# Two transformer layers with SwiGLU FFNs and an RWKV, attention, convolution mixer

A Trainium2 kernel in raw Bass, and a series of changes to it. Each change is traced through the code, then its result is given.

The kernel runs DEPTH = 2 layers over T = 640 tokens; each layer has an FFN, a mixer and a second FFN. The sync engine loads weight blocks into RAW, the scalar engine rounds them into WSP[s][:, 0] and GPSIMD writes the remainder into WSP[s][:, 1], so the tensor engine forms each weight product, per chunk and token half, from three matmuls into PSUM. In the FFN the scalar engine writes the Silu of the gate into SGB, the vector engine multiplies it by the other half into HB, and the two engines split HB into HID. All five engines run their own instruction streams inside one block, with dynamic loops over layers and tiles. Named counting semaphores order them, many of them raised by one or two increments at start-up so that a threshold can be a constant plus the tile index.

## The inputs

The reference program's inputs, by name, type and shape:

~~~text
x_prompt: float32 [1, 512, 1024]
x_sample: float32 [8, 16, 1024]
cache_sb_k: float32 [2, 8, 128, 4, 64]
cache_sb_v: float32 [2, 8, 128, 4, 64]
state_wkv: float32 [2, 8, 4, 64, 64]
state_shift: float32 [2, 8, 896]
state_conv: float32 [2, 8, 2, 256]
state_pool: float32 [2, 8, 15, 256]
norm_g: float32 [2, 6, 1024]
ffn_w_gate: float32 [2, 2, 1024, 2816]
ffn_w_up: float32 [2, 2, 1024, 2816]
ffn_w_down: float32 [2, 2, 2816, 1024]
w_in: float32 [2, 1024, 2688]
w_out: float32 [2, 1024, 1024]
pool_w: float32 [2, 4, 64, 64]
pool_scale: float32 [2, 256]
rwkv_mu: float32 [2, 896]
rwkv_w0: float32 [2, 256]
rwkv_w2: float32 [2, 32, 256]
rwkv_a0: float32 [2, 256]
rwkv_a2: float32 [2, 32, 256]
rwkv_g2: float32 [2, 64, 256]
rwkv_k_k: float32 [2, 256]
rwkv_k_a: float32 [2, 256]
rwkv_r_k: float32 [2, 4, 64]
rwkv_ln_w: float32 [2, 256]
rwkv_ln_b: float32 [2, 256]
conv_w: float32 [2, 3, 256]
~~~

## The kernel

This version passes the check below. Parts that the changes do not touch are left out, as marked.

~~~python
import math
from contextlib import ExitStack
import concourse.bass as bass
from concourse import mybir
from concourse.alu_op_type import AluOpType as ALU
F32 = mybir.dt.float32
F32R = mybir.dt.float32r
ACT = mybir.ActivationFunctionType
P = 128
DEPTH, D, TP, NSTR, TS, PAST = 2, 1024, 512, 8, 16, 128
T = TP + NSTR * TS
TT = T // P
PT = TP // P
HALF = T // 2
DC = D // P
G = D // 4
GC = G // P
NH, HD = 4, 64
FF = 2816
FT = FF // P
RANKS = (32, 32, 64)
RWKV_IN = 3 * G + sum(RANKS)
RC = RWKV_IN // P
POOL_ST, CONV_W = 15, 3
PROJ = G + RWKV_IN + 6 * G
SLOTS = 8
CH = 64
NCH = P // CH
DECAY = math.exp(-0.5)
EPS, GN_EPS = 1e-6, 64e-5
W_RWKV = [8, 4, 5, 2, 3, 6, 7]
W_SB = [15, 16, 17, 18, 19, 20]
W_CONV = [9, 10, 11, 12, 13, 14]
W_POOL = [0, 1]
W_TILES = W_RWKV + W_SB + W_CONV + W_POOL
NW = len(W_TILES)
DOWN_CUTS = [(0, 8), (8, 15), (15, 22)]
FFN_BLOCKS = FT + len(DOWN_CUTS) * DC // 2
MIX_BLOCKS = [(NW + 1) // 2 + DC // 2, NW // 2 + DC // 2]
LAYER_BLOCKS = [2 * FFN_BLOCKS + m for m in MIX_BLOCKS]
VEC = {}
for _n, _c in (("norm_g", 6 * DC), ("pool_scale", GC), ("mu", RC), ("w0", GC), ("a0", GC), ("k_k", GC),
               ("k_a", GC), ("r_k", GC), ("ln_w", GC), ("ln_b", GC), ("conv_w", CONV_W * GC)):
    VEC[_n] = (sum(c for _, c in VEC.values()), _c)
NV = sum(c for _, c in VEC.values())
CON = {}
for _n, _c in (("ident", P), ("ones", P), ("headones", P), ("see_prompt", P), ("see_sample", P),
               ("reset", T), ("icnt", GC * 16), ("iw", GC),
               ("tri_prompt", 2 * P), ("tri_sample", 2 * P), ("level1", P), ("levels", 6 * P),
               ("rowmask", NSTR)):
    CON[_n] = (sum(c for _, c in CON.values()), _c)
NCON = sum(c for _, c in CON.values())
KEPT = CON["reset"][0]
def constants(np):
    t = np.zeros((P, NCON), np.float32)
    def put(name, a):
        at, n = CON[name]
        t[:, at:at + n] = a.reshape(P, n)
# ... lines 59 to 65 left out
    put("reset", np.tile(np.where(tok < TP, tok % CH != 0, (tok - TP) % TS != 0) * 1.0, (P, 1)))
# ... lines 67 to 76 left out
SAMPLE_LEVELS, PROMPT_LEVELS = 3, 5
UNITS = (PT + 1) * NH
def build(nc, io):
    es = ExitStack()
    with es:
        sems = {}
        def sem(name):
            if name not in sems:
                sems[name] = es.enter_context(nc.semaphore(name))
            return sems[name]
        def sb(name, shape, dt=F32, stack=es):
            return stack.enter_context(nc.sbuf_tensor(name, shape, dt))
        XT = sb("xT", [P, DC, T])
        RAW = [sb(f"w_raw{s}", [P, SLOTS, P]) for s in (0, 1)]
        WSP = [sb(f"w_split{s}", [P, 2, SLOTS, P], F32R) for s in (0, 1)]
        SCR = sb("scratch", [P, 2, T])
        ACC = sb("square_sums", [P, T])
        CONS = sb("consts", [P, KEPT])
        VROW = sb("vec_rows", [NV, P])
        LV = sb("layer_vecs", [P, NV])
        KA1 = sb("one_minus_k_a", [P, GC])
        COLS = sb("token_cols", [P, TT])
        EPSC = sb("eps_cols", [P, 3])
        SMALLW = sb("rank_weights", [P, G])
        scope = ExitStack()
        H = sb("h_split", [P, DC, 2, T], F32R, scope)
        scope.close()
        scope = ExitStack()
        Y = sb("y", [P, DC, T], stack=scope)
# ... lines 106 to 108 left out
        HID = sb("hidden_split", [P, FT, 2, T], F32R, scope)
        scope.close()
        scope = ExitStack()
        IO = sb("token_rows", [P, TT, D], stack=scope)
        scope.close()
        scope = ExitStack()
        YM = sb("y_mixer", [P, DC, T], stack=scope)
        scope.close()
        mix = ExitStack()
        XS = sb("xs", [P, RC, T], stack=mix)
        SBQ = sb("sb_qkv", [P, 6, T], stack=mix)
        CS = sb("decay_sum", [P, GC, T], stack=mix)
        CSP = sb("decay_sum_before", [P, GC, T], stack=mix)
        BA = sb("kk_a", [P, GC, T], stack=mix)
        KK = sb("kk", [P, GC, T], stack=mix)
        GA = sb("gate", [P, GC, T], stack=mix)
        BV = sb("bonus_v", [P, GC, T], stack=mix)
        scope = ExitStack()
        RWP = sb("rw_prompt", [P, RC, 1 + TP], stack=scope)
        RWS = sb("rw_sample", [P, RC, NSTR, 1 + TS], stack=scope)
        PBP = sb("pool_prompt", [P, GC, POOL_ST + TP], stack=scope)
        PBS = sb("pool_sample", [P, GC, NSTR, POOL_ST + TS], stack=scope)
        CV = sb("conv_in", [P, 6, T], stack=scope)
        ZP = sb("z_prompt", [P, GC, 2 + TP], stack=scope)
        ZS = sb("z_sample", [P, GC, NSTR, 2 + TS], stack=scope)
        RESET = sb("reset", [P, T], stack=scope)
        ICNT = sb("inv_counts", [P, GC, 16], stack=scope)
        IW = sb("inv_windows", [P, GC], stack=scope)
        scope.close()
        scope = ExitStack()
        VT = sb("v_rows", [P, TT, G], stack=scope)
        VC = sb("v_cache", [P, NSTR, G], stack=scope)
        KC = sb("k_cache", [P, NSTR, G], stack=scope)
        KCT = sb("k_cacheT", [P, GC, NSTR, PAST], stack=scope)
        QM = sb("q_masked", [P, GC, NSTR * (P + TS)], stack=scope)
        KE = sb("keep", [P, 2, TP + 8], stack=scope)
        AT = sb("attnT", [P, 2, 4, P], stack=scope)
        scope.close()
        scope = ExitStack()
        LTG = sb("beta_scores", [P, NH, 2, P], stack=scope)
        KTG = sb("kappa_scores", [P, NH, 2, P], stack=scope)
        X = sb("inv", [P, NH, P], stack=scope)
        XTR = sb("invT", [P, NH, P], stack=scope)
        NT = sb("level_blocks", [P, 2, NH, P], stack=scope)
        T1 = sb("level_product", [P, NH, P], stack=scope)
        AR = sb("alpha_rho_by_head", [P, 2, GC, 2, P], stack=scope)
        AF = sb("alpha", [P, GC, P], stack=scope)
        RF = sb("rho", [P, GC, P], stack=scope)
        BK = sb("beta_kappa", [P, 2, GC, P], stack=scope)
        TOK = sb("beta_kappa_v_rows", [P, 3, G], stack=scope)
        MVS = sb("mv", [P, G], stack=scope)
        RH = sb("rhs", [P, G], stack=scope)
        NU = sb("minus_u", [P, G], stack=scope)
        ST = sb("state_prompt", [P, GC, P], stack=scope)
        STS = sb("state_sample", [P, NSTR, GC, P], stack=scope)
        TRI = sb("triangles", [P, 2, P], stack=scope)
        LEV1 = sb("level1_mask", [P, P], stack=scope)
        LEV = sb("level_masks", [P, 6, P], stack=scope)
        ROWM = sb("row_masks", [P, NSTR], stack=scope)
        scope.close()
        mix.close()
        IDENT = CONS[:, CON["ident"][0]:CON["ident"][0] + P]
        ONES = CONS[:, CON["ones"][0]:CON["ones"][0] + P]
        HEADS = CONS[:, CON["headones"][0]:CON["headones"][0] + P]
        SEE = [CONS[:, CON[n][0]:CON[n][0] + P] for n in ("see_prompt", "see_sample")]
        PS = es.enter_context(nc.psum_tensor("ps", [P, 8, 512], F32))
        PSF = PS[:].rearrange("p b n -> p (b n)")
        def pset(q):
            return PS[:, 2 * q:2 * q + 2, 0:HALF]
        def halves(ap):
            return ap.rearrange("p (a n) -> p a n", a=2)
        def vec(name, c):
            return LV[:, VEC[name][0] + c:VEC[name][0] + c + 1]
        SGB, HB = SCR[:, 0, :], SCR[:, 1, :]
        SQR = [SCR[:, 0, :], ACC[:, :]]
        STIN = BV[:].rearrange("p g t -> p (g t)")[:, 0:RWKV_IN]
        STIN2 = KK[:].rearrange("p g t -> p (g t)")
        PW = BV[:].rearrange("p g t -> p (g t)")[:, RWKV_IN:RWKV_IN + 2 * P].rearrange("p (g n) -> p g n", g=2)
        CVF = CV[:].rearrange("p s t -> p (s t)")
        TAIL = SCR[:].rearrange("p s t -> p (s t)")
        OUTS = RWP[:].rearrange("p c t -> p (c t)")
        KT = SCR[:].rearrange("p s t -> p (s t)").rearrange("p (i n) -> p i n", i=TT)
        KCF = KC[:].rearrange("p b n -> p (b n)")
        SIG = KCF[:, 0:2 * TP].rearrange("p (s n) -> p s n", s=2)
        AW = KCF[:, 2 * TP:4 * TP].rearrange("p (s n) -> p s n", s=2)
        EXPS = SCR[:].rearrange("p s t -> p (s t)")[:, 0:3 * G].rearrange("p (k g n) -> p k g n", k=3, g=GC)
        BP = SCR[:].rearrange("p s t -> p (s t)")[:, 3 * G:5 * G].rearrange("p (k g n) -> p k g n", k=2, g=GC)
        SBF = SBQ[:].rearrange("p s t -> p (s t)")
        SN = SBF[:, 0:NSTR * G].rearrange("p (b g n) -> p b g n", b=NSTR, g=GC)
        NM = SBF[:, NSTR * G:NSTR * G + 2 * 512].rearrange("p (k b n) -> p k b n", k=2, b=NSTR)
        block = es.enter_context(nc.Block())
        def base(l, s, seg):
            return l * LAYER_BLOCKS[s] + (0, FFN_BLOCKS, FFN_BLOCKS + MIX_BLOCKS[s])[seg]
# ... lines 202 to 206 left out
        def _(sp):
            def load_block(s, k, src, n=SLOTS):
                sp.wait_ge(sem(f"hi_ready{s}"), k + 1)
                sp.wait_ge(sem(f"lo_ready{s}"), k + 1)
                sp.sem_inc(sem("slot_seen"), 1)
                sp.dma_start(RAW[s][:, 0:n, :], src).then_inc(sem(f"raw_loaded{s}"), 16)
            def load_ffn(l, f):
                k0, k1 = base(l, 0, 2 * f), base(l, 1, 2 * f)
                with sp.Fori(0, FT) as j:
                    load_block(0, k0 + j, w_gu_v[0][l, f, :, :, bass.ds(j * P, P)])
                    load_block(1, k1 + j, w_gu_v[1][l, f, :, :, bass.ds(j * P, P)])
                with sp.Fori(0, DC // 2) as i:
                    for m in (0, 1):
                        for b, (r0, r1) in enumerate(DOWN_CUTS):
                            q = m * 3 + b
                            load_block(q % 2, base(l, q % 2, 2 * f) + FT + i * 3 + q // 2,
                                       w_dn_v[l, f, :, r0:r1, bass.ds((i * 2 + m) * P, P)], r1 - r0)
            sp.dma_start(CONS[:], io["consts"][:, 0:KEPT]).then_inc(sem("consts_loaded"), 16)
# ... lines 225 to 227 left out
            with sp.Fori(0, DEPTH) as l:
# ... lines 229 to 244 left out
                for t, w in enumerate(W_TILES):
                    load_block(t % 2, (k0, k1)[t % 2] + t // 2, w_in_v[l, :, :, w * P:(w + 1) * P])
                    if t == 1:
                        sp.wait_ge(sem("y_added"), 1 + (l * 3 + 1) * DC)
                        sp.dma_start(STIN[0:NSTR, :], io["state_shift"][l]).then_inc(sem("state_loaded"), 16)
                        sp.dma_start(STIN2[0:2 * NSTR, 0:G], io["state_conv"][l].rearrange("b t n -> (b t) n")).then_inc(sem("state_loaded"), 16)
# ... lines 251 to 312 left out
        def _(pool):
            def low(s, k):
                pool.wait_ge(sem(f"hi_ready{s}"), k + 2)
                nc.gpsimd.tensor_tensor(WSP[s][:, 1], RAW[s][:], WSP[s][:, 0].bitcast(F32), ALU.subtract).then_inc(sem(f"lo_ready{s}"), 1)
            for s in (0, 1):
                pool.sem_inc(sem(f"lo_ready{s}"), 1)
            with pool.Fori(0, DEPTH) as l:
                with pool.Fori(0, FFN_BLOCKS) as b:
# ... lines 321 to 333 left out
        def _(act):
            A = nc.scalar.activation
            def round_weights(s, k):
                act.wait_ge(sem(f"raw_loaded{s}"), 16 * (k + 1))
                act.wait_ge(sem(f"block_used{s}"), k)
                A(WSP[s][:, 0], RAW[s][:], ACT.Copy).then_inc(sem(f"hi_ready{s}"), 1)
            def after_block(s, k):
                act.wait_ge(sem(f"block_used{s}"), k + 1)
                round_weights(s, k + 1)
            def prenorm(p):
                for c in range(DC):
                    act.wait_ge(sem("x_ready"), p * DC + c + 1)
                    if c >= 2:
                        act.wait_ge(sem("squares_summed"), p * DC + c - 1)
                    A(SQR[c % 2], XT[:, c, :], ACT.Square).then_inc(sem("squares"), 1)
                act.wait_ge(sem("squares_summed"), (p + 1) * DC)
                A(COLS[:], PS[:, 7, 0:TT], ACT.Sqrt, bias=EPSC[:, 0:1], scale=1.0 / D).then_inc(sem("pre_root"), 1)
                for c in range(DC):
                    act.wait_ge(sem("h_full"), p * DC + c + 1)
                    A(H[:, c, 0, :], SCR[:, c % 2, :], ACT.Copy).then_inc(sem("h_hi"), 1)
            def y_tiles(p, blocks, Y=Y):
                with act.Fori(0, DC // 2) as i:
                    for m in (0, 1):
                        blk = blocks(i, m)
                        for s, k in blk[:-1]:
                            after_block(s, k)
                        s, k = blk[-1]
                        after_block(s, k)
                        act.wait_ge(sem("y_copied"), 3 + p * DC + i * 2 + m)
                        act.wait_ge(sem("y_added"), 1 + p * DC + i * 2 + m)
                        A(SGB, Y[:, i * 2 + m, :], ACT.Square).then_inc(sem("y_squares"), 1)
            def postnorm(p, half):
                act.wait_ge(sem("post_summed"), p + 1)
                four = 4.0 if half else 1.0
                A(COLS[:], PS[:, 7, 0:TT], ACT.Sqrt, bias=EPSC[:, 1:2] if half else EPSC[:, 0:1], scale=four / D).then_inc(sem("post_root"), 1)
            def ffn(l, f):
                n = l * 2 + f
                with act.Fori(0, FT // 2) as i:
                    for jj in (0, 1):
                        j = i * 2 + jj
                        k0, k1 = base(l, 0, 2 * f) + j, base(l, 1, 2 * f) + j
                        act.wait_ge(sem("block_used0"), k0 + 1)
                        act.wait_ge(sem("hidden"), 2 + n * FT + j)
                        A(halves(SGB), pset(2 * jj), ACT.Silu).then_inc(sem("silu"), 1)
                        round_weights(0, k0 + 1)
                        after_block(1, k1)
                        act.wait_ge(sem("hidden"), 3 + n * FT + j)
                        A(HID[:, j, 0, :], HB, ACT.Copy).then_inc(sem("hidden_hi"), 1)
                y_tiles(l * 3 + 2 * f, lambda i, m: [((m * 3 + b) % 2, base(l, (m * 3 + b) % 2, 2 * f) + FT + i * 3 + (m * 3 + b) // 2) for b in range(3)])
                postnorm(l * 3 + 2 * f, True)
            act.wait_ge(sem("zeroed"), 1)
            nc.scalar.copy(EPSC[:, 2:3], EPSC[:, 0:1]).then_inc(sem("silu"), 1)
            act.drain()
            nc.scalar.copy(EPSC[:, 2:3], EPSC[:, 0:1]).then_inc(sem("y_squares"), 1)
            act.drain()
            nc.scalar.copy(EPSC[:, 2:3], EPSC[:, 0:1]).then_inc(sem("u_out"), 1)
            for name in ("silu", "u_out", "hi_ready0", "hi_ready1"):
                act.sem_inc(sem(name), 1)
            round_weights(0, 0)
            round_weights(1, 0)
            with act.Fori(0, DEPTH) as l:
                prenorm(l * 3)
                ffn(l, 0)
                prenorm(l * 3 + 1)
                for t, w in enumerate(W_TILES):
                    k = base(l, t % 2, 1) + t // 2
                    act.wait_ge(sem(f"block_used{t % 2}"), k + 1)
                    src = pset(t % 2)
                    if w in W_RWKV or w in W_POOL:
# ... lines 403 to 405 left out
                        A(dp[:, c, pre + HALF:pre + TP], src[:, 1, 0:TP - HALF], ACT.Copy)
                        A(ds[:, c, :, pre:], src[:, 1, TP - HALF:HALF].rearrange("p (b t) -> p b t", b=NSTR), ACT.Copy).then_inc(sem("u_out"), 1)
                    else:
                        dst = SBQ[:, w - W_SB[0], :] if w in W_SB else CV[:, w - W_CONV[0], :]
                        A(halves(dst), src, ACT.Copy).then_inc(sem("u_out"), 1)
                    round_weights(t % 2, k + 1)
                act.wait_ge(sem("xs_ready"), l + 1)
# ... lines 413 to 440 left out
                def attnT_out(u):
                    act.wait_ge(sem("attn_turned"), l * UNITS + u + 1)
                    if u >= 2:
                        act.wait_ge(sem("attn_done"), l * UNITS + u - 1)
                    nb = (u // NH + 1) if u < PT * NH else 2
                    A(AT[:, u % 2, 0:nb, :], PS[:, 2 + u % 2, 0:nb * P].rearrange("p (b n) -> p b n", b=nb), ACT.Copy).then_inc(sem("attnT_out"), 1)
# ... lines 447 to 462 left out
                for tt in range(TT):
# ... lines 464 to 466 left out
                    if tt:
                        act.wait_ge(sem("rule_tile_done"), q)
                    A(EXPS[:, 0], CS[:, :, ts], ACT.Exp, scale=-DECAY)
                    A(EXPS[:, 1], CS[:, :, ts], ACT.Exp, scale=DECAY)
                    A(EXPS[:, 2], CSP[:, :, ts], ACT.Exp, scale=-DECAY)
                    act.drain().then_inc(sem("exps_ready"), 1)
                    act.wait_ge(sem("scores_in"), q + 1)
# ... lines 474 to 511 left out
        def _(dve):
            V = nc.vector
# ... lines 514 to 518 left out
                def full(c):
                    V.scalar_tensor_tensor(out=SCR[:, c % 2, :], in0=XT[:, c, :], scalar=vec("norm_g", norm_index + c),
                                           in1=PSF[:, 2048:2048 + T], op0=ALU.mult, op1=ALU.mult).then_inc(sem("h_full"), 1)
# ... lines 522 to 529 left out
            def rstd_rows():
                V.reciprocal(COLS[:], COLS[:])
                fence()
                V.tensor_tensor(ACC[:].rearrange("p (i n) -> p i n", i=TT), IDENT.unsqueeze(1).broadcast_to([P, TT, P]),
                                COLS[:].unsqueeze(2).broadcast_to([P, TT, P]), ALU.mult).then_inc(sem("diagonals"), 1)
            def y_tiles(p, blocks, Y=Y):
                V.memset(ACC[:], 0.0)
                fence()
                with dve.Fori(0, DC // 2) as i:
                    for m in (0, 1):
                        s, k = blocks(i, m)[-1]
                        dve.wait_ge(sem(f"block_used{s}"), k + 1)
                        V.tensor_copy(halves(Y[:, i * 2 + m, :]), pset(m)).then_inc(sem("y_copied"), 1)
                        dve.wait_ge(sem("y_squares"), 2 + p * DC + i * 2 + m)
                        V.tensor_tensor(ACC[:], ACC[:], SGB, ALU.add)
                        fence().then_inc(sem("y_added"), 1)
            def postnorm(p, Y=Y):
                dve.wait_ge(sem("post_root"), p + 1)
                rstd_rows()
                dve.wait_ge(sem("post_spread"), p + 1)
                for c in range(DC):
                    V.tensor_tensor(HB, Y[:, c, :], PSF[:, 2048:2048 + T], ALU.mult)
                    fence()
                    V.scalar_tensor_tensor(out=XT[:, c, :], in0=HB, scalar=vec("norm_g", norm_index + c), in1=XT[:, c, :],
                                           op0=ALU.mult, op1=ALU.add)
                    fence().then_inc(sem("x_ready"), 1)
            def ffn(l, f):
                n = l * 2 + f
                with dve.Fori(0, FT // 2) as i:
                    for jj in (0, 1):
                        j = i * 2 + jj
                        dve.wait_ge(sem("silu"), 3 + n * FT + j)
                        dve.wait_ge(sem("block_used1"), base(l, 1, 2 * f) + j + 1)
                        V.tensor_tensor(halves(HB), halves(SGB), pset(2 * jj + 1), ALU.mult)
                        fence().then_inc(sem("hidden"), 1)
                        dve.wait_ge(sem("hidden_hi"), n * FT + j + 1)
                        V.tensor_tensor(HID[:, j, 1, :], HB, HID[:, j, 0, :].bitcast(F32), ALU.subtract)
                        fence().then_inc(sem("hidden_split"), 1)
            V.memset(EPSC[:, 0:1], EPS)
            V.memset(EPSC[:, 1:2], 4 * EPS)
            V.memset(EPSC[:, 2:3], EPS)
            fence().then_inc(sem("zeroed"), 1)
            dve.wait_ge(sem("silu"), 2)
            dve.wait_ge(sem("y_squares"), 1)
            dve.wait_ge(sem("u_out"), 2)
            V.memset(EPSC[:, 2:3], GN_EPS)
            fence().then_inc(sem("hidden"), 1)
            fence().then_inc(sem("y_copied"), 1)
            for name in ("hidden", "y_copied", "y_added", "vec_ready"):
                dve.sem_inc(sem(name), 1)
            for i in range(TT):
                dve.wait_ge(sem("x_turned"), i + 1)
                V.tensor_copy(XT[:, :, i * P:(i + 1) * P], PSF[:, (i % 2) * 1024:(i % 2) * 1024 + 1024].rearrange("p (c n) -> p c n", c=DC))
                fence().then_inc(sem("x_placed"), 1)
            fence().then_inc(sem("x_ready"), DC)
            with dve.Fori(0, DEPTH) as l:
                dve.wait_ge(sem("vec_turned"), l + 1)
                V.tensor_copy(LV[:], PS[:, 6, 0:NV])
                fence()
                V.tensor_scalar(KA1[:], LV[:, VEC["k_a"][0]:VEC["k_a"][0] + GC], -1.0, 1.0, ALU.mult, ALU.add)
                fence().then_inc(sem("vec_ready"), 1)
                norm_index = 0
                prenorm(l * 3)
                ffn(l, 0)
                y_tiles(l * 3, lambda i, m: [((m * 3 + b) % 2, base(l, (m * 3 + b) % 2, 0) + FT + i * 3 + (m * 3 + b) // 2) for b in range(3)])
                norm_index = DC
                postnorm(l * 3)
# ... lines 597 to 608 left out
                fence().then_inc(sem("state_placed"), 1)
                dve.wait_ge(sem("u_out"), 2 + l * NW + len(W_RWKV))
                V.tensor_tensor(XS[:, :, 0:TP], RWP[:, :, 0:TP], RWP[:, :, 1:1 + TP], ALU.subtract)
                for c in range(RC):
# ... lines 613 to 619 left out
                R_, K_, V_ = XS[:, 0:2, :], XS[:, 2:4, :], XS[:, 4:6, :]
                dve.wait_ge(sem("u_out"), 2 + l * NW + NW)
                for g in range(GC):
                    V.tensor_scalar(KK[:, g, :], K_[:, g, :], vec("k_k", g), None, ALU.mult)
# ... lines 624 to 663 left out
                NP, NSX = POOL_ST + TP, POOL_ST + TS
                DIF = CVF[:, 0:GC * T].rearrange("p (g t) -> p g t", g=GC)
# ... lines 666 to 753 left out
                for tt in range(TT):
# ... lines 755 to 758 left out
                    EP, EN, EPP = EXPS[:, 0], EXPS[:, 1], EXPS[:, 2]
# ... lines 760 to 783 left out
                    def level(v):
                        return LEV[:, v, :].unsqueeze(1).broadcast_to([P, NH, P])
# ... lines 786 to 863 left out
                ffn(l, 1)
                y_tiles(l * 3 + 2, lambda i, m: [((m * 3 + b) % 2, base(l, (m * 3 + b) % 2, 2) + FT + i * 3 + (m * 3 + b) // 2) for b in range(3)])
                norm_index = 5 * DC
                postnorm(l * 3 + 2)
        @block.tensor
        def _(pe):
            MM = nc.tensor.matmul
            def turn(out, in_):
                return nc.tensor.transpose(out, in_, IDENT[0:in_.shape[0], 0:in_.shape[0]])
            def split_product(q, s, slot, mov, first, last):
                hi, lo = WSP[s][:, 0, slot, :], WSP[s][:, 1, slot, :]
                for a in (0, 1):
                    out = PS[:, 2 * q + a, 0:HALF]
                    cols = slice(a * HALF, (a + 1) * HALF)
                    MM(out, hi, mov[:, 0, cols], start=first, stop=False)
                    MM(out, hi, mov[:, 1, cols], start=False, stop=False)
                    end = MM(out, lo, mov[:, 0, cols], start=False, stop=last)
                return end
            def token_sums(src, first, last):
                for i in range(TT):
                    end = MM(PS[:, 7, i:i + 1], src[:, i * P:(i + 1) * P], ONES[:, 0:1], start=first and i == 0, stop=last, skip_group_check=True)
                return end
            def spread():
                MM(PS[:, 4, :], ONES, ACC[:, 0:512], start=True, stop=True)
                return MM(PS[:, 5, 0:P], ONES, ACC[:, 512:T], start=True, stop=True)
            def prenorm(p):
                for c in range(DC):
                    pe.wait_ge(sem("squares"), p * DC + c + 1)
                    token_sums(SQR[c % 2], c == 0, c == DC - 1).then_inc(sem("squares_summed"), 1)
                pe.wait_ge(sem("diagonals"), 2 * p + 1)
                spread().then_inc(sem("pre_spread"), 1)
            def postnorm(p):
                pe.wait_ge(sem("y_added"), 1 + (p + 1) * DC)
                token_sums(ACC[:], True, True).then_inc(sem("post_summed"), 1)
                pe.wait_ge(sem("diagonals"), 2 * p + 2)
                spread().then_inc(sem("post_spread"), 1)
            def from_h(q, s, k, p, wait_h):
                pe.wait_ge(sem(f"lo_ready{s}"), k + 2)
                for c in range(DC):
                    if wait_h:
                        pe.wait_ge(sem("h_ready"), p * DC + c + 1)
                    end = split_product(q, s, c, H[:, c], c == 0, c == DC - 1)
                end.then_inc(sem(f"block_used{s}"), 1)
            def ffn(l, f):
                n, p = l * 2 + f, l * 3 + 2 * f
                with pe.Fori(0, FT // 2) as i:
                    for jj in (0, 1):
                        j = i * 2 + jj
                        pe.wait_ge(sem("silu"), 1 + n * FT + j)
                        from_h(2 * jj, 0, base(l, 0, 2 * f) + j, p, jj == 0)
                        pe.wait_ge(sem("hidden"), 1 + n * FT + j)
                        from_h(2 * jj + 1, 1, base(l, 1, 2 * f) + j, p, False)
                with pe.Fori(0, DC // 2) as i:
                    for m in (0, 1):
                        pe.wait_ge(sem("y_copied"), 1 + p * DC + i * 2 + m)
                        pe.wait_ge(sem("hidden"), 1 + n * FT + FT)
                        for b, (r0, r1) in enumerate(DOWN_CUTS):
                            s = (m * 3 + b) % 2
                            pe.wait_ge(sem(f"lo_ready{s}"), base(l, s, 2 * f) + FT + i * 3 + (m * 3 + b) // 2 + 2)
                            if m == 0:
                                pe.wait_ge(sem("hidden_split"), n * FT + r1)
                            for r in range(r0, r1):
                                end = split_product(m, s, r - r0, HID[:, r], r == 0, r == FT - 1)
                            end.then_inc(sem(f"block_used{s}"), 1)
                postnorm(p)
# ... lines 929 to 937 left out
            with pe.Fori(0, DEPTH) as l:
# ... lines 939 to 943 left out
                with pe.Fori(0, NW // 2) as i:
                    for m in (0, 1):
                        pe.wait_ge(sem("u_out"), 1 + l * NW + i * 2 + m)
                        from_h(m, m, base(l, m, 1) + i, l * 3 + 1, m == 0)
                pe.wait_ge(sem("u_out"), 1 + l * NW + NW - 1)
                from_h(0, 0, base(l, 0, 1) + NW // 2, l * 3 + 1, False)
                pe.wait_ge(sem("state_loaded"), (l + 1) * 3 * 16)
# ... lines 951 to 958 left out
                pe.wait_ge(sem("gates_ready"), l + 1)
                pe.wait_ge(sem("u_out"), 2 + l * NW + NW)
                pe.wait_ge(sem("state_placed"), l + 1)
                def rank_product(lo, hi, o, q):
                    for a in (0, 1):
                        end = MM(PS[:, 2 * q + a, 0:HALF], SMALLW[lo:hi, o * P:(o + 1) * P], XS[lo:hi, 6, a * HALF:(a + 1) * HALF], start=True, stop=True)
                    return end
                def head_sums(src, q):
                    for g in range(GC):
                        for a in (0, 1):
                            end = MM(PS[:, 2 * (q + g) + a, 0:HALF], HEADS, src[:, g, a * HALF:(a + 1) * HALF], start=True, stop=True)
                    return end
# ... lines 971 to 1031 left out
                def turn_attn(u):
                    nb = (u // NH + 1) if u < PT * NH else 2
                    pe.wait_ge(sem("attn_ready"), l * UNITS + u + 1)
                    if u >= 2:
                        pe.wait_ge(sem("attnT_out"), l * UNITS + u - 1)
                    for b in range(nb):
                        end = turn(PS[:, 2 + u % 2, b * P:(b + 1) * P], AW[:, u % 2, b * P:(b + 1) * P])
                    end.then_inc(sem("attn_turned"), 1)
                def values(u):
                    i, h = u // NH, u % NH
                    pr, g = slice(64 * (h % 2), 64 * (h % 2) + 64), h // 2
                    hc = slice(h * HD, (h + 1) * HD)
                    pe.wait_ge(sem("attnT_out"), l * UNITS + u + 1)
                    if i < PT:
                        for b in range(i + 1):
                            end = MM(PS[pr, 4 + g, i * P:(i + 1) * P], VT[:, b, hc], AT[:, u % 2, b, :], start=b == 0, stop=b == i)
                    else:
                        MM(PS[pr, 6 + g, 0:P], VT[:, PT, hc], AT[:, u % 2, 1, :], start=True, stop=False, skip_group_check=True)
                        for b in range(NSTR):
                            end = MM(PS[pr, 6 + g, b * TS:(b + 1) * TS], VC[:, b, hc], AT[:, u % 2, 0, b * TS:(b + 1) * TS], start=False, stop=b == NSTR - 1, skip_group_check=True)
                    end.then_inc(sem("attn_done"), 1)
                pe.wait_ge(sem("kcT_out"), l + 1)
# ... lines 1054 to 1065 left out
                pe.wait_ge(sem("attn_hi"), l + 1)
                def heads():
                    for h in range(NH):
                        yield h, h // 2, h % 2, slice(h * HD, (h + 1) * HD), slice(64 * (h % 2), 64 * (h % 2) + 64)
                for tt in range(TT):
# ... lines 1071 to 1078 left out
                    if sample:
                        pe.wait_ge(sem("prompt_state_out"), l + 1)
                    for h, g, e, hc, pr in heads():
                        MM(PSF[:, h * 256:h * 256 + 256], BK[:, 0, g, :], AR[:, e, g, :, :].rearrange("p a n -> p (a n)"), start=True, stop=True)
                        MM(PSF[:, 1024 + h * 256:1280 + h * 256], BK[:, 1, g, :], AR[:, e, g, :, :].rearrange("p a n -> p (a n)"), start=True, stop=True)
# ... lines 1084 to 1091 left out
                    pe.wait_ge(sem("scores_masked"), q + 1)
                    for h, g, e, hc, pr in heads():
                        MM(PS[:, 7, hc], KTG[:, h, 0, :], TOK[:, 2, hc], start=True, stop=True)
                    for h, g, e, hc, pr in heads():
                        MM(PS[pr, 2 + g, 0:P], TOK[:, 2, hc], KTG[:, h, 1, :], start=True, stop=False, skip_group_check=True)
                    for v in range(nlev):
                        pe.wait_ge(sem("inverse"), lev0 + q + v + 1)
                        for h, g, e, hc, pr in heads():
                            end = MM(PS[:, 4, h * P:(h + 1) * P], NT[:, (v + 1) % 2, h, :], X[:, h, :], start=True, stop=True)
                        end.then_inc(sem("product_in"), 1)
                        pe.wait_ge(sem("product_out"), lev0 + v + 1)
                        for h, g, e, hc, pr in heads():
                            end = MM(PS[:, 5, h * P:(h + 1) * P], T1[:, h, :], XTR[:, h, :], start=True, stop=True)
                        if v + 1 < nlev:
                            for h, g, e, hc, pr in heads():
                                end = MM(PS[:, 6, h * P:(h + 1) * P], XTR[:, h, :], T1[:, h, :], start=True, stop=True)
                        end.then_inc(sem("update_in"), 1)
                    pe.wait_ge(sem("inverse"), lev0 + q + nlev + 1)
                    if not sample:
                        for c in range(NCH):
# ... lines 1112 to 1119 left out
                            pe.wait_ge(sem("rhs_ready"), l * (PT * NCH + 1) + n + 1)
                            for h, g, e, hc, pr in heads():
                                end = MM(PS[r, 1, hc], XTR[:, h, r], RH[:, hc], start=True, stop=True)
                            end.then_inc(sem("u_in"), 1)
                            pe.wait_ge(sem("u_done"), l * (PT * NCH + 1) + n + 1)
                            for g in range(GC):
                                gc = slice(g * P, (g + 1) * P)
                                MM(PS[:, 4, gc], TOK[r, 0, gc], NU[r, gc], start=True, stop=False)
                                end = MM(PS[:, 4, gc], TOK[r, 1, gc], TOK[r, 2, gc], start=False, stop=True)
                            end.then_inc(sem("state_in"), 1)
                            for h, g, e, hc, pr in heads():
                                end = MM(PS[pr, 2 + g, r], NU[:, hc], LTG[:, h, 1, r], start=False, stop=True, skip_group_check=True)
                        end.then_inc(sem("yr_in"), 1)
                        if tt == PT - 1:
                            pe.wait_ge(sem("state_ready"), (l + 1) * PT * NCH)
                            for g in range(GC):
                                end = turn(PS[:, 4, g * P:(g + 1) * P], ST[:, g, :])
                            end.then_inc(sem("prompt_state_in"), 1)
                    else:
                        pe.wait_ge(sem("wkv_loaded"), (l + 1) * 4 * 16)
                        for b in range(NSTR):
                            for g in range(GC):
                                at = (b * GC + g) * P
                                end = turn(PSF[:, at:at + P], SN[:, b, g, :])
                        end.then_inc(sem("stateT_in"), 1)
                        pe.wait_ge(sem("stateT_out"), l + 1)
                        for h, g, e, hc, pr in heads():
                            MM(PS[pr, 2 + g, 0:P], TOK[:, 2, hc], KTG[:, h, 1, :], start=True, stop=False, skip_group_check=True)
                        for b in range(NSTR):
                            for g in range(GC):
                                cs = slice(g * P + b * TS, g * P + (b + 1) * TS)
                                end = MM(PS[:, 4, cs], STS[:, b, g, :], AF[:, g, b * TS:(b + 1) * TS], start=True, stop=True)
                        end.then_inc(sem("state_rhs_in"), 1)
                        for b in range(NSTR):
                            for g in range(GC):
                                MM(PS[:, 2 + g, b * TS:(b + 1) * TS], STS[:, b, g, :], RF[:, g, b * TS:(b + 1) * TS], start=False, stop=False, skip_group_check=True)
                        pe.wait_ge(sem("state_rhs_out"), l + 1)
                        T1F = T1[:].rearrange("p h n -> p (h n)")
                        for g in range(GC):
                            end = turn(PS[:, 0, g * P:(g + 1) * P], T1F[:, g * P:(g + 1) * P])
                        end.then_inc(sem("rhs_in"), 1)
                        pe.wait_ge(sem("rhs_ready"), l * (PT * NCH + 1) + PT * NCH + 1)
                        for h, g, e, hc, pr in heads():
                            end = MM(PS[:, 1, hc], XTR[:, h, :], RH[:, hc], start=True, stop=True)
                        end.then_inc(sem("u_in"), 1)
                        pe.wait_ge(sem("u_done"), l * (PT * NCH + 1) + PT * NCH + 1)
                        for h, g, e, hc, pr in heads():
                            end = MM(PS[pr, 2 + g, 0:P], NU[:, hc], LTG[:, h, 1, :], start=False, stop=True, skip_group_check=True)
                        end.then_inc(sem("yr_in"), 1)
                        for h, g, e, hc, pr in heads():
                            gc = slice(g * P, (g + 1) * P)
                            pe.wait_ge(sem("spread_u"), l * NH + h + 1)
# ... lines 1172 to 1201 left out
_INS = ["x_prompt", "x_sample", "cache_sb_k", "cache_sb_v", "state_wkv", "state_shift", "state_conv", "state_pool",
# ... lines 1203 to 1205 left out
_OUTS = [("y_prompt", (1, TP, D)), ("y_sample", (NSTR, TS, D)),
# ... lines 1207 to 1212 left out
def kernel(**inputs):
    import concourse.bacc as _bacc
    import numpy as _np
    from concourse.bass_utils import run_bass_kernel_spmd as _run
    nc = _bacc.Bacc("TRN2", target_bir_lowering=False, num_devices=1)
    arrays, io = {}, {}
    for name in _INS:
        a = _np.ascontiguousarray(inputs[name])
        arrays[f"in_{name}"] = a
        io[name] = nc.dram_tensor(f"in_{name}", a.shape, mybir.dt.from_np(a.dtype), kind="ExternalInput").ap()
    arrays["in_consts"] = constants(_np)
    io["consts"] = nc.dram_tensor("in_consts", (P, NCON), F32, kind="ExternalInput").ap()
    for name, shape in _OUTS:
        io[name] = nc.dram_tensor(f"out_{name}", shape, F32, kind="ExternalOutput").ap()
# ... lines 1227 to 1230 left out
~~~

## The check

Each version is built for the chip and then run in the instruction-level simulator with its race detector on. The run must end, and the outputs must be finite and agree with the reference within bounds. A version can fail by a data race (a PSUM bank conflict among them), a semaphore race, a deadlock, NaN or inf, wrong values, a read of memory that it has not written, or a refusal by the build. The simulator fills memory that was never written with NaN and refuses most reads of bytes that still belong to an earlier tile.

## Change 1, to the kernel above

~~~diff
--- before.py
+++ after.py
@@ -1,4 +1,3 @@
-import math
 from contextlib import ExitStack
 import concourse.bass as bass
 from concourse import mybir
@@ -26,7 +25,7 @@
 SLOTS = 8
 CH = 64
 NCH = P // CH
-DECAY = math.exp(-0.5)
+DECAY = float(__import__("math").exp(-0.5))
 EPS, GN_EPS = 1e-6, 64e-5
 W_RWKV = [8, 4, 5, 2, 3, 6, 7]
 W_SB = [15, 16, 17, 18, 19, 20]
@@ -569,9 +568,9 @@
             V.memset(EPSC[:, 1:2], 4 * EPS)
             V.memset(EPSC[:, 2:3], EPS)
             fence().then_inc(sem("zeroed"), 1)
-            dve.wait_ge(sem("silu"), 2)
+            dve.wait_ge(sem("silu"), 1)
             dve.wait_ge(sem("y_squares"), 1)
-            dve.wait_ge(sem("u_out"), 2)
+            dve.wait_ge(sem("u_out"), 1)
             V.memset(EPSC[:, 2:3], GN_EPS)
             fence().then_inc(sem("hidden"), 1)
             fence().then_inc(sem("y_copied"), 1)
@@ -1137,6 +1136,8 @@
                             end.then_inc(sem("prompt_state_in"), 1)
                     else:
                         pe.wait_ge(sem("wkv_loaded"), (l + 1) * 4 * 16)
+                        for h, g, e, hc, pr in heads():
+                            pass
                         for b in range(NSTR):
                             for g in range(GC):
                                 at = (b * GC + g) * P
~~~

The change computes DECAY through an inline import, adds an empty loop over heads() on the tensor engine, and lowers the vector engine's start-up waits on silu and u_out from 2 to 1. Two things are to be checked: whether silu at 1 means that the first scalar copy into EPSC[:, 2:3] has finished, and whether u_out at 1 means that the last one has finished before GN_EPS is written.

The scalar engine issues three copies into `EPSC[:, 2:3]`, which on completion add 1 to silu, y_squares and u_out in turn. An `act.drain()` stands after the first and after the second. The loop with `act.sem_inc(sem(name), 1)` comes after all three copies and adds 1 more to silu and to u_out. The first copy therefore has two drains between it and the extra silu increment, and y_squares, whose only start-up increment is the second copy's completion, is still awaited at 1. The first copy has finished before the memset, so this place holds.

No drain follows the third copy. The Trainium skill's PSUM page says that semaphore operations run on the sequencer, which waits only until earlier instructions are dispatched. The `sem_inc` on u_out can thus take effect while the third copy is in flight. `dve.wait_ge(sem("u_out"), 1)` is met by that increment or by the copy's completion, whichever arrives first. If it is the `sem_inc`, `V.memset(EPSC[:, 2:3], GN_EPS)` runs unordered against the copy, which can leave EPS in the column: a semaphore race on u_out.

Verdict: it fails with a semaphore race.

Result: the version failed with a semaphore race.

~~~text
SemaphoreRace: DVE (I-2283) waits for semaphore $141 u_out >= 1, which can be met by Activation (I-916) (incremented it to 1) and also by Activation (I-918) (incremented it to 2): on hardware the wait may pass after either.
~~~

## Change 2, to the kernel above

~~~diff
--- before.py
+++ after.py
@@ -373,11 +373,11 @@
                         j = i * 2 + jj
                         k0, k1 = base(l, 0, 2 * f) + j, base(l, 1, 2 * f) + j
                         act.wait_ge(sem("block_used0"), k0 + 1)
-                        act.wait_ge(sem("hidden"), 2 + n * FT + j)
+                        act.wait_ge(sem("hidden"), 1 + n * FT + j)
                         A(halves(SGB), pset(2 * jj), ACT.Silu).then_inc(sem("silu"), 1)
                         round_weights(0, k0 + 1)
                         after_block(1, k1)
-                        act.wait_ge(sem("hidden"), 3 + n * FT + j)
+                        act.wait_ge(sem("hidden"), 2 + n * FT + j)
                         A(HID[:, j, 0, :], HB, ACT.Copy).then_inc(sem("hidden_hi"), 1)
                 y_tiles(l * 3 + 2 * f, lambda i, m: [((m * 3 + b) % 2, base(l, (m * 3 + b) % 2, 2 * f) + FT + i * 3 + (m * 3 + b) // 2) for b in range(3)])
                 postnorm(l * 3 + 2 * f, True)
~~~

The change lowers by one both thresholds at which the scalar engine waits on hidden inside ffn. Two things are to be checked: whether the Silu for tile j overwrites SGB only after the vector engine's product for tile j - 1 has read it, and whether the copy into HID[:, j, 0, :] reads HB only after the product for tile j has been written there.

At start-up hidden receives 1 from `fence().then_inc(sem("hidden"), 1)` and 1 from the vector engine's `sem_inc`, so it stands at 2 before the first product. The product for tile j raises it to 3 + n * FT + j. The Silu's new threshold, 1 + n * FT + j, is reached with the product for tile j - 2. For n = 0 and j = 1 it is 2, met before product 0 has read SGB. This place is broken, but the scalar queue reaches the copy for tile 0 earlier.

With n = 0 and j = 0 the copy waits for hidden at 2, which the two start-up increments already give. Of the waits before it, `after_block(1, k1)` needs block_used1 at k1 + 1, the same event that releases `V.tensor_tensor(halves(HB), halves(SGB), pset(2 * jj + 1), ALU.mult)`. The `round_weights` call in between waits for a load that does not depend on the product, and nothing puts the product's write of HB before `A(HID[:, j, 0, :], HB, ACT.Copy)`. The copy reads HB in a data race with the multiplication.

Verdict: it fails with a data race.

Result: the version failed with a data race.

~~~text
RaceCondition: Single-core race (core 0)
READ(scratch) without proper synchronization with prior op WRITE(scratch) which is DVE instruction #30, but this READ is only synchronized with DVE instructions through #29.
Prior Instruction I-2408 : DVE TensorTensor wait:S[block_used1]>=R[DVE_tmp_2405] out=[dt.float32@scratch_set+640:[[1280, 128], [1, 640]]] in=[dt.float32@scratch_set:[[1280, 128], [1, 640]], dt.float32@ps_set+1024:[[4096, 128], [512, 2], [1, 320]]] op=AluOpType.mult 
Current Instruction I-1052 : ACT Activation out=[dt.float32r@hidden_split_set:R[Activation_tmp_1050][[28160, 128], [1, 640]]] in=[dt.float32@scratch_set+640:[[1280, 128], [1, 640]], 0, 1, 0] func=ActivationFunctionType.Copy  update:S[hidden_hi]++1
~~~

## Change 3, to the kernel above

~~~diff
--- before.py
+++ after.py
@@ -893,12 +893,12 @@
                 pe.wait_ge(sem("diagonals"), 2 * p + 1)
                 spread().then_inc(sem("pre_spread"), 1)
             def postnorm(p):
-                pe.wait_ge(sem("y_added"), 1 + (p + 1) * DC)
+                pe.wait_ge(sem("y_added"), (p + 1) * DC)
                 token_sums(ACC[:], True, True).then_inc(sem("post_summed"), 1)
                 pe.wait_ge(sem("diagonals"), 2 * p + 2)
                 spread().then_inc(sem("post_spread"), 1)
             def from_h(q, s, k, p, wait_h):
-                pe.wait_ge(sem(f"lo_ready{s}"), k + 2)
+                pe.wait_ge(sem(f"lo_ready{s}"), k + 1)
                 for c in range(DC):
                     if wait_h:
                         pe.wait_ge(sem("h_ready"), p * DC + c + 1)
~~~

The change lowers by one the tensor engine's wait on y_added in postnorm and its wait on lo_ready in from_h. Two things are to be checked: whether token_sums reads ACC only after the last squared tile of the pass has been added, and whether split_product reads WSP[s][:, 1] only after low has written the low parts of block k.

y_added gets 1 at start-up and 1 per output tile, so after pass p it is 1 + (p + 1) * DC. With p = 0 the new threshold is 8, reached by the start-up increment and seven tiles. The eighth `V.tensor_tensor(ACC[:], ACC[:], SGB, ALU.add)` may still be writing ACC when `token_sums` reads it. This is a fault, but `postnorm(p)` is the last line of the tensor engine's `ffn`, behind every `from_h` call there.

lo_ready gets 1 from `pool.sem_inc(sem(f"lo_ready{s}"), 1)` and 1 from each `low`, so the low parts of block k are complete at k + 2. The first `from_h` of the first `ffn` has s = 0 and k = 0 and now waits for 1, which the start-up increment alone supplies. Its other wait, on h_ready, concerns H, not the weights. `MM(out, lo, mov[:, 0, cols], start=False, stop=last)` can therefore read `WSP[0][:, 1]` before GPSIMD's subtraction for block 0 has written it: a data race on the first block.

Verdict: it fails with a data race.

Result: the version failed with a data race.

~~~text
RaceCondition: Single-core race (core 0)
READ(w_split0) without proper synchronization with prior op WRITE(w_split0) which is Pool instruction #6, but this READ is only synchronized with Pool instructions through #4.
Prior Instruction I-813 :  PL TensorTensor wait:S[hi_ready0]>=R[Pool_tmp_810] out=[dt.float32r@w_split0_set+1024:[[2048, 128], [1, 1024]]] in=[dt.float32@w_raw0_set:[[1024, 128], [1, 1024]], dt.float32@w_split0_set:[[2048, 128], [1, 1024]]] op=AluOpType.subtract  update:S[lo_ready0]++1
Current Instruction I-3967 :  PE Matmult out=[dt.float32@ps_set:[[4096, 128], [1, 320]]] in=[dt.float32r@h_split_set:[[10240, 128], [1, 320]], dt.float32r@w_split0_set+1024:[[2048, 128], [1, 128]]] start_tensor_calc=False stop_tensor_calc=False tile_size=(128, 128) tile_position=(0, 0) 
~~~
